# A change to a kernel

A Trainium2 kernel in raw Bass. Each change is traced through the code before it is run; then its result is given, and at the end why.

## The inputs

From the reference program:

~~~python
D_MODEL = 1024
BATCH = 1
SEQ = 128
DEPTH = 2
DEC_BATCH = 1
DEC_SEQ = 512
PAST_LEN = 128
GRID_W = 64
N_HEADS = 8
HEAD_DIM = 64
W_ATT = N_HEADS * HEAD_DIM
NA_ROWS = 8
NA_COLS = 16
NA_SPAN = 2 * NA_COLS
ROPE_BASE = 10000.0
Q_BLOCK = 128
W_CONV = 512
CONV_K = 31
W_POOL = 512
POOL_WINDOWS = (2, 4, 8, 16)
POOL_GROUP = W_POOL // len(POOL_WINDOWS)
W_SGU = 512
SGU_GROUPS = 4
SGU_GROUP_W = W_SGU // SGU_GROUPS
SGU_CHUNK = 128
N_BRANCH = 4
BRANCH_W = 512
N_EXPERTS = 16
EC_CAPACITY = 2
D_EXPERT = 1024
EPS = 1e-6
NEG_INF = -1e30
IN_SIZES = (W_ATT, W_ATT, W_ATT, 2 * W_CONV, W_POOL, W_SGU, W_SGU, N_BRANCH * D_MODEL)
D_IN = sum(IN_SIZES)
IN_SPLITS = tuple(int(s) for s in np.cumsum(IN_SIZES)[:-1])
kernel_name = "hybrid_diffusion_parallel_mixer_step"
_drawn_inputs = setup_inputs
def setup_inputs(seed: int = 0) -> dict:
    key = jax.random.key(seed)
    ks = iter(jax.random.split(key, 40))
    nrm = lambda shape, s: jax.random.normal(next(ks), shape, jnp.float32) * s
    D = D_MODEL
    return {
        'x_prompt': nrm((BATCH, SEQ, D), 1.0),
        'x_sample': nrm((DEC_BATCH, DEC_SEQ, D), 1.0),
        'cache_k': nrm((DEC_BATCH, DEPTH, N_HEADS, PAST_LEN, HEAD_DIM), 1.0),
        'cache_v': nrm((DEC_BATCH, DEPTH, N_HEADS, PAST_LEN, HEAD_DIM), 1.0),
        'c': nrm((DEC_BATCH, D), 1.0),
        'c_ctx': nrm((D,), 1.0),
        'w_ada': nrm((DEPTH, D, 6 * D), 0.5 * D ** -0.5),
        'b_ada': nrm((DEPTH, 6 * D), 0.02),
        'norm1_g': 1.0 + nrm((DEPTH, D), 0.02),
        'w_in': nrm((DEPTH, D, D_IN), D ** -0.5),
        'rpb': nrm((DEPTH, N_HEADS, 2 * NA_ROWS - 1, 2 * NA_COLS - 1), 0.1),
        'conv_w': nrm((DEPTH, CONV_K, W_CONV), CONV_K ** -0.5),
        'conv_b': nrm((DEPTH, W_CONV), 0.02),
        'conv_ln_g': 1.0 + nrm((DEPTH, W_CONV), 0.02),
        'conv_ln_b': nrm((DEPTH, W_CONV), 0.02),
        'pool_w': nrm((DEPTH, len(POOL_WINDOWS), POOL_GROUP, POOL_GROUP), POOL_GROUP ** -0.5),
        'pool_scale': 1.0 + nrm((DEPTH, W_POOL), 0.02),
        'sgu_ln_g': 1.0 + nrm((DEPTH, W_SGU), 0.02),
        'sgu_ln_b': nrm((DEPTH, W_SGU), 0.02),
        'sgu_w': nrm((DEPTH, SGU_GROUPS, SGU_CHUNK, SGU_CHUNK), SGU_CHUNK ** -0.5),
        'sgu_b': 1.0 + nrm((DEPTH, SGU_GROUPS, SGU_CHUNK), 0.02),
        'w_branch': nrm((DEPTH, N_BRANCH, BRANCH_W, D), BRANCH_W ** -0.5),
        'w_out': nrm((DEPTH, D, D), D ** -0.5),
        'norm2_g': 1.0 + nrm((DEPTH, D), 0.02),
        'w_router': nrm((DEPTH, D, N_EXPERTS), D ** -0.5),
        'w1': nrm((DEPTH, N_EXPERTS, D, D_EXPERT), D ** -0.5),
        'w3': nrm((DEPTH, N_EXPERTS, D, D_EXPERT), D ** -0.5),
        'w2': nrm((DEPTH, N_EXPERTS, D_EXPERT, D), D_EXPERT ** -0.5),
        'final_g': 1.0 + nrm((D,), 0.02),
    }
def setup_inputs(seed=0):
    import zlib
    import numpy as np
    out = dict(_drawn_inputs(seed))
    spreads = {}
    factors = {'cache_k': 3.915,
     'cache_v': 3.288,
     'norm1_g': 2.902,
     'rpb': 8.0,
     'conv_b': 7.116,
     'conv_ln_g': 8.0,
     'conv_ln_b': 21.395,
     'pool_scale': 8.0,
     'sgu_ln_g': 8.0,
     'sgu_ln_b': 8.0,
     'sgu_b': 8.0,
     'norm2_g': 6.863,
     'final_g': 7.448}
    for name, (base, spread) in spreads.items():
        noise = np.random.default_rng([zlib.crc32(name.encode()), seed]).standard_normal(out[name].shape)
        drawn = base * np.exp(spread * noise) if base else spread * noise
        out[name] = __import__('jax').numpy.asarray(drawn.astype(out[name].dtype))
    for name, factor in factors.items():
        out[name] = (out[name] * factor).astype(out[name].dtype)
    return out
~~~

## The kernel

This version passes the check below. Parts that the changes do not touch are left out, as marked.

~~~python
from contextlib import ExitStack
import numpy as np
import concourse.bass as bass
from concourse import mybir
F32 = mybir.dt.float32
U32 = mybir.dt.uint32
ALU = mybir.AluOpType
ACT = mybir.ActivationFunctionType
AX = mybir.AxisListType.X
P = 128
LAYERS = 2
D = 1024
KC = D // P
LAT, CTX = 512, 128
TOK = LAT + CTX
HALF = TOK // 2
TT = TOK // P
HEADS, HD = 8, 64
PAIRS = HEADS // 2
GRID_W, ROWS, COLS = 64, LAT // 64, 16
BW = 512
BC = BW // P
# ... lines 23 to 27 left out
PLEN = PPAD + LAT + PPAD + CTX + PPAD
PCTX = PPAD + LAT + PPAD
NE = 16
# ... lines 31 to 55 left out
for _l in range(LAYERS):
    _order = [("ada", _n) for _n in range(ADA_EARLY[0])] if _l == 0 else []
    for _name in PHASES:
        _n = ada_phase(_l, _name)
        _order += [(_name, 0)] + ([("ada", _n)] if _n is not None else [])
# ... lines 61 to 90 left out
PER_LAYER = dict(
    x_stored=16, x_back=16, params_in=16, cache_in=32, ffn_zeroed=32, pads_zero=1,
    tile_done=33, conv_sig=8, conv_in=8, pool_in=8, u_ready=4, zv_ready=5, q_in=8, k_in=8, v_in=8,
# ... lines 94 to 100 stand in the diff
    rows_turned=34, xs_parked=32, xs_ready=32, a_done=32, b_done=32, b_used=32, sil_ready=32, act_ready=32,
    y_done=32, y_copied=32, y_turned=32, y_scaled=33, ffn_in0=16, ffn_in1=16, ffn_turned=8, ffn_added=16)
# ... lines 103 to 111 left out
CON, NCON = _layout([("cos", LAT), ("sin", LAT), ("ident", P), ("ones", P), ("perm", P),
# ... lines 113 to 117 left out
def step_kernel(nc, a):
    with ExitStack() as ctx:
# ... lines 120 to 131 left out
        sq = sb("sq", 2 * 656)
        sig = sb("sig", 2 * TOK)
# ... lines 134 to 138 left out
        PS = [ctx.enter_context(nc.psum_tensor(f"ps{i}", [P, 2, 512], F32)) for i in range(4)]
# ... lines 140 to 145 left out
        ones, ident, perm = con("ones", P), con("ident", P), con("perm", P)
# ... lines 147 to 149 left out
        sq2 = sq[:, :].rearrange("p (b t) -> p b t", b=2)
        sig2 = sig[:, :].rearrange("p (b t) -> p b t", b=2)
        br_att = region_b[:, 0:2560].rearrange("p (c t) -> p c t", c=BC)
# ... lines 153 to 155 left out
        YP = CPAD + LAT + CPAD + CTX + CPAD
        ypad = region_b[:, 0:BC * YP].rearrange("p (b t) -> p b t", b=BC)
        vT = br_att
        ada_row = region_x[:, 0:1024].rearrange("p (b n) -> p b n", b=2)
        ada_row_next = region_b[:, 2048:3072].rearrange("p (b n) -> p b n", b=2)
        mod_next = sig[:, 0:96].rearrange("p (c g) -> p c g", g=2)
# ... lines 162 to 166 left out
        qs = region_m[:, 0:2560].rearrange("p (c t) -> p c t", c=PAIRS)
        q_rot = region_m[:, 2560:4608].rearrange("p (c t) -> p c t", c=PAIRS)
        kctx = region_m[:, 4608:5120].rearrange("p (c t) -> p c t", c=PAIRS)
        k_rot = region_r[:, 0:2048].rearrange("p (c t) -> p c t", c=PAIRS)
        val = region_r[:, 2048:4608].rearrange("p (t c) -> p t c", t=TT)
        ck = region_r[:, 4608:5120].rearrange("p (c t) -> p c t", c=PAIRS)
        cv = region_r[:, 5120:5632]
# ... lines 174 to 180 stand in the diff
        nmax, rsum, rinv = small[:, 0:2], small[:, 2:4], small[:, 4:6]
        stats6 = small[:, 8:38].rearrange("p (t s) -> p t s", t=TT)
        stats2 = small[:, 38:48].rearrange("p (t s) -> p t s", t=TT)
        vroot = small[:, 48:53]
        merged = region_x[:, :].rearrange("p (k t) -> p k t", k=KC)
        h_tok = region_x[:, :].rearrange("p (t d) -> p t d", t=TT)
# ... lines 187 to 200 left out
        aff = rstd[:, 0:80].rearrange("p (t e) -> p t e", t=TT)
# ... lines 202 to 208 left out
        stored, kv_stored, bias_in = sem("stored"), sem("kv_stored"), sem("bias_in")
# ... lines 210 to 223 left out
        S = {n: sem(n) for n in names}
# ... lines 225 to 231 left out
            def link(ins, name=own):
                eng.wait_ge(S[name], inc(ins, name))
            return link, inc
        def needs(eng, l):
            def need(name, n):
                eng.wait_ge(S[name], l * PER_LAYER[name] + n)
            return need
        @block.sync
        def _(sp):
            def load(n, src, turns=0):
                s = n % SLOTS
                sp.wait_ge(slot_used[s], first_in_slot(n) + 1 + turns)
                sp.dma_start(ring[:, s * 4096:(s + 1) * 4096], src).then_inc(slot_loaded[s], 16)
            sp.dma_start(region_m[:, :], a["x0"]).then_inc(start_in, 16)
            for slot in range(SLOTS):
                sp.sem_inc(slot_used[slot], 1)
# ... lines 248 to 267 left out
            sp.wait_ge(kv_stored, 2 * 16 * LAYERS)
        @block.tensor
        def _(pe):
# ... lines 271 to 284 left out
            def over_partitions(ps, total, ranges, done):
                for b, t0, t1 in ranges:
                    last = (pe.matmul if b else mm)(ps[:, b, 0:t1 - t0], ones, total[:, t0:t1], start=True, stop=True)
                last.then_inc(done, 1)
# ... lines 289 to 291 left out
            def layer(l):
# ... lines 293 to 312 left out
                def project(w, m, split):
                    ps = tile_slot()
                    for k in range(KC):
                        if tile[0] == 1:
                            pe.wait_ge(S["h_ready"], 2 * (KC * NORM_AT["in", l] + k + 1))
                        for b, t0, t1 in columns(split):
                            args = dict(start=k == 0, stop=k == KC - 1)
                            at = (ps[:, b, 0:t1 - t0], w[:, k, m * P:(m + 1) * P], h[:, k, t0:t1])
                            last = (pe.matmul if (k, b) == (KC - 1, 1) else mm)(*at, **args)
                    last.then_inc(S["tile_done"], 1)
                def ada_rows(l, n, ps):
# ... lines 324 to 326 left out
                    for k in range(KC):
                        g = k % 4
                        last = (pe.matmul if k == KC - 1 else mm)(
                            ps[32 * g:32 * (g + 1), 0, :], cond[:, 2 * k:2 * k + 32], w[:, k, :], start=k < 4,
                            stop=k >= 4, tile_position=(0, 32 * g))
                    last.then_inc(S["ada_rows"], 1)
                    read(BLOCK_AT[l]["ada", n])
                def ada_turn(l, n, ps, row):
                    pe.wait_ge(S["ada_row_in"], ADA_BLOCKS * l + n + 1)
                    for m in range(4):
                        last = pe.transpose(ps[:, 1, m * P:(m + 1) * P], row[:, n % 2, m * P:(m + 1) * P], ident)
                    last.then_inc(S["ada_turned"], 1)
# ... lines 339 to 365 left out
                for t in range(TT):
                    ps = tile_slot()
                    for k in range(KC):
                        last = (pe.matmul if k == KC - 1 else mm)(
                            ps[:, 0, :], h[:, k, t * P:(t + 1) * P], w[:, k, :], start=k == 0, stop=k == KC - 1)
                    last.then_inc(S["tile_done"], 1)
# ... lines 372 to 388 left out
                def turn(name, src, m, n):
# ... lines 390 to 392 left out
                    else:
                        need("pool_ready", 2 * BC)
                    pe.matmul(PS[3][:, n % 2, :], perm, src[:, m, 0:LAT], start=True,
                              stop=True).then_inc(S["turned"], 1)
                def turn_values():
                    need("v_in", 2 * PAIRS)
                    for t in range(TT):
                        if t < 2:
                            need("roped", 8)
                        else:
                            need("v_tok", t - 1)
                        for m in range(PAIRS):
                            last = pe.transpose(PS[3][:, t % 2, m * P:(m + 1) * P], vT[:, m, t * P:(t + 1) * P], ident)
                        last.then_inc(S["v_turned"], 1)
                def mix_tokens(g):
                    if g == 0:
                        need("v_tok", TT)
                        need("sgu_norm", TT)
                    else:
                        need("sgu_ready", g)
                    for t in range(TT):
                        last = pe.matmul(PS[3][:, t // 4, (t % 4) * P:(t % 4 + 1) * P],
                                         gv[:, t, g * P:(g + 1) * P], par("sgu_w", BW)[:, g * P:(g + 1) * P],
                                         start=True, stop=True)
                    last.then_inc(S["sgu_mixed"], 1)
                for phase in ("q", "k", "val"):
                    w = weights(block_at[phase, 0])
                    for m in range(PAIRS):
# ... lines 421 to 424 left out
                        elif phase == "k":
                            turn("q_in", qs, m, m)
                        else:
# ... lines 428 to 494 stand in the diff
                        if i:
                            need("gate_sig", 2 * i)
                        else:
                            need("v_in", 2 * PAIRS - 2)
                        for k in range(KC):
                            for b, t0, t1 in columns(split):
                                last = (pe.matmul if (k, b) == (KC - 1, 1) else mm)(
                                    PS[0][:, b, 0:t1 - t0], wg[:, k, (m % 4) * P:(m % 4 + 1) * P],
# ... lines 503 to 510 stand in the diff
                        if i:
                            need("br_used", i)
                        else:
                            need("v_in", 2 * PAIRS)
                        for k in range(BC):
                            for b, t0, t1 in columns(split):
                                rhs = src[:, k, CCTX:CLEN] if n == 1 and b else src[:, k, t0:t1]
                                last = (pe.matmul if (k, b) == (BC - 1, 1) else mm)(
                                    PS[1][:, b, 0:t1 - t0], wb[:, k, m * P:(m + 1) * P],
# ... lines 520 to 526 stand in the diff
                    read(base + 1)
                    read(base + 2)
                need("br_used", i)
                for m in range(KC):
# ... lines 531 to 533 left out
                    for k in range(KC):
                        for b, t0, t1 in columns("group"):
                            last = (pe.matmul if (k, b) == (KC - 1, 1) else mm)(
                                PS[m % 2][:, b, 0:t1 - t0], w[:, k, (m % 4) * P:(m % 4 + 1) * P],
                                merged[:, k, t0:t1], start=k == 0, stop=k == KC - 1)
                    last.then_inc(S["out_done"], 1)
                    if m % 4 == 3:
                        read(block_at["out", m // 4])
                def next_ada(*steps):
                    for step, n in steps:
                        if l + 1 == LAYERS:
                            return
                        if step == "rows":
# ... lines 547 to 551 left out
                next_ada(("rows", 0))
                norm_sum(("mix", l))
                next_ada(("turn", 0), ("rows", 1), ("turn", 1), ("rows", 2))
                for k in range(KC):
                    pe.wait_ge(S["h_ready"], 2 * (KC * NORM_AT["mix", l] + k + 1))
                    at = PAR["router"] + k * NE
                    grp = slice(32 * (k % 4), 32 * (k % 4) + 32)
                    for b, t0, t1 in columns("half"):
                        last = (mm if (k, b) < (KC - 1, 1) else pe.matmul)(
                            PS[3][grp, b, 0:HALF], params[:, at:at + 32], h[:, k, t0:t1], start=k < 4, stop=k >= 4,
                            tile_position=(0, grp.start))
                last.then_inc(S["logits"], 1)
                def turn_h2(t):
                    if t:
                        need("h2_tok", t)
                    for k in range(KC):
                        last = pe.transpose(PS[0][:, k // 4, (k % 4) * P:(k % 4 + 1) * P],
                                            h[:, k, t * P:(t + 1) * P], ident)
                    last.then_inc(S["h2_turned"], 1)
                turn_h2(0)
                need("logit_rows", 1)
                for t in range(TT):
                    last = pe.transpose(PS[2][:, t // 4, (t % 4) * P:(t % 4 + 1) * P],
                                        logit_row.rearrange("p b t -> p (b t)")[:, t * P:(t + 1) * P], ident)
                last.then_inc(S["logit_turned"], 1)
                next_ada(("turn", 2))
                need("aff_ready", 1)
                for t in range(TT):
                    last = pe.transpose(PS[2][0:NE, t // 4, (t % 4) * P:(t % 4 + 1) * P], aff[:, t, :], ident)
                last.then_inc(S["aff_turned"], 1)
# ... lines 582 to 590 left out
                pe.transpose(PS[3][0:CAP, 0, NE:2 * NE], best_at, ident[0:NE, 0:NE]).then_inc(S["best_turned"], 1)
# ... lines 592 to 598 left out
                def turn_rows(g, fetched, b=0):
                    pe.wait_ge(rows_in, l * (16 * FETCHES) + fetched * 16)
                    for k in range(4):
                        last = (pe.transpose if k == 3 else turn)(
                            PS[2][:, b, k * CAP:(k + 1) * CAP], xs_half[b][:, k * P:(k + 1) * P], ident[0:CAP, 0:CAP])
                    last.then_inc(S["rows_turned"], 1)
                def turn_y(j):
                    need("y_copied", j + 1)
                    need("y_scaled", j + 1)
                    for k in range(4):
                        last = (pe.transpose if k == 3 else turn)(
                            yt_ps[0:CAP, k * P:(k + 1) * P], yT[:, k, :], ident)
                    last.then_inc(S["y_turned"], 1)
# ... lines 612 to 652 left out
                for k in range(KC):
# ... lines 654 to 657 left out
                    for t in range(TT):
                        last = pe.transpose(PS[k % 2][:, t // 4, (t % 4) * P:(t % 4 + 1) * P],
                                            ffn_tok[:, t, k * P:(k + 1) * P], ident)
                    last.then_inc(S["ffn_turned"], 1)
# ... lines 662 to 667 left out
        def _(sc):
# ... lines 669 to 673 left out
            def square(key, k, src, n):
# ... lines 675 to 677 left out
                sc.activation(dst, src, ACT.Square).then_inc(S["squared"], 1)
            def root(var, ap):
                sc.wait_ge(S["var_ready"], var)
                sc.activation(ap, ap, ACT.Sqrt).then_inc(S["root_ready"], 1)
            def modulate(l, norm):
                at = KC * NORM_AT["mix" if norm else "in", l]
                sc.wait_ge(S["mod_ready"], 2 * l + norm + 1)
                for k in range(KC):
                    sc.wait_ge(S["xr_ready"], at + k + 1)
                    for g, (t0, t1) in enumerate(((0, LAT), (LAT, TOK))):
                        sc.activation(h[:, k, t0:t1], h[:, k, t0:t1], ACT.Identity,
                                      scale=msc[:, norm, k, g:g + 1],
                                      bias=mod3[:, 24 * norm + k, g:g + 1]).then_inc(S["h_ready"], 1)
            def ada_rows_in(l, n, ps, row):
                sc.wait_ge(S["ada_rows"], ADA_BLOCKS * l + n + 1)
                sc.activation(row[:, n % 2, :], ps[:, 0, :], ACT.Copy).then_inc(S["ada_row_in"], 1)
            def ada_parts_in(l, n, ps):
# ... lines 695 to 697 left out
                sc.activation(ada_part, ps[:, 1, :].rearrange("p (m g c) -> p m g c", m=4, g=4)[:, :, :, 0:2],
                              ACT.Copy).then_inc(S["ada_part_in"], 1)
            def layer(l):
# ... lines 701 to 743 left out
                for g in range(BC):
                    ps = tile_of("pool", g)
                    sc.activation(zp[:, g, PPAD:PPAD + LAT], ps[:, 0, :], ACT.Copy).then_inc(S["pool_in"], 1)
                    sc.activation(zp[:, g, PCTX:PCTX + CTX], ps[:, 1, 0:CTX], ACT.Copy).then_inc(S["pool_in"], 1)
# ... lines 748 to 753 left out
                sc.dma_start(ck, a["ck"][l]).then_inc(S["cache_in"], 16)
                sc.dma_start(cv, a["cv"][l]).then_inc(S["cache_in"], 16)
# ... lines 756 to 769 left out
                def pool_out(g):
                    need("poolw_done", g + 1)
                    for b, t0, t1 in ((0, 0, LAT), (1, LAT, TOK)):
                        sc.activation(br_pool[:, g, t0:t1], PS[3][:, b, 0:t1 - t0], ACT.Copy,
                                      scale=par("pool_scale", BC)[:, g:g + 1]).then_inc(S["pool_ready"], 1)
                def by_group(phase, m, dst, ctx_dst, scale, name):
                    ps = tile_of(phase, m)
                    sc.activation(group_major(dst), in_rows(ps[:, 0, :]), ACT.Copy, scale=scale).then_inc(S[name], 1)
                    sc.activation(ctx_dst, ps[:, 1, 0:CTX], ACT.Copy, scale=scale).then_inc(S[name], 1)
                    ada_between(phase, m)
                need("x_stored", 16)
                for m in range(PAIRS):
                    by_group("q", m, qs[:, m, 0:LAT], qs[:, m, LAT:TOK], HD ** -0.5, "q_in")
                    if m == 1:
                        root(3 * l + 2, vroot)
                        for c in range(BC):
                            need("conv_norm", 2 + c + 1)
                            sc.activation(br_conv[:, c, 0:CLEN], br_conv[:, c, 0:CLEN], ACT.Silu,
                                          scale=par("conv_g", BC)[:, c:c + 1],
                                          bias=par("conv_beta", BC)[:, c:c + 1]).then_inc(S["conv_ready"], 1)
                    pool_out(m)
                for m in range(PAIRS):
                    by_group("k", m, k_rot[:, m, :], kctx[:, m, :], 1.0, "k_in")
                for m in range(PAIRS):
                    by_group("val", m, vT[:, m, 0:LAT], vT[:, m, LAT:TOK], 1.0, "v_in")
# ... lines 795 to 812 stand in the diff
                        need("o_done", len(units))
                        sc.wait_ge(kv_stored, l * 32 + 32)
                        need("x_stored", 16)
                        sc.dma_start(region_m[:, :], a["x_store"]).then_inc(S["x_back"], 16)
                    for m in range(KC):
# ... lines 818 to 824 left out
                                sc.activation(gate[:, t0:t1], PS[0][:, b, 0:t1 - t0],
                                              ACT.Sigmoid).then_inc(S["gate_sig"], 1)
# ... lines 827 to 841 stand in the diff
                    square(("mix", l), k, x[:, k, :], TOK)
                if l + 1 < LAYERS:
# ... lines 844 to 851 left out
                sc.activation(logit_row, PS[3][:, :, 0:HALF], ACT.Copy).then_inc(S["logit_rows"], 1)
# ... lines 853 to 856 left out
                sc.activation(aff, aff, ACT.Exp).then_inc(S["aff_exp"], 1)
                need("aff_turned", 1)
                sc.activation(affT[:, 0:LAT], PS[2][0:NE, 0, :], ACT.Copy).then_inc(S["aff_copied"], 1)
                sc.activation(affT[:, LAT:TOK], PS[2][0:NE, 1, 0:CTX], ACT.Copy).then_inc(S["aff_copied"], 1)
                def h_rows_out(t):
                    need("h2_turned", t + 1)
                    sc.activation(h_tok[:, t, :].rearrange("p (b d) -> p b d", b=2), PS[0][:, :, :],
                                  ACT.Copy).then_inc(S["h2_tok"], 1)
# ... lines 865 to 911 left out
        def _(v):
# ... lines 913 to 934 left out
            def layer(l):
# ... lines 936 to 983 left out
                for t in range(TT):
# ... lines 985 to 989 left out
                link(v.reciprocal(vroot, vroot))
                for t in range(TT):
# ... lines 992 to 995 left out
                def rope(n, src, dst, m, name):
                    need(name, 2 * (m + 1))
                    need("turned", n + 1)
                    link(v.tensor_tensor(sig[:, 0:LAT], PS[3][:, n % 2, :], sinT, ALU.mult))
                    link(v.tensor_tensor(dst[:, m, :], src[:, m, 0:LAT], cosT, ALU.mult))
                    link(v.tensor_tensor(dst[:, m, :], dst[:, m, :], sig[:, 0:LAT], ALU.add), "roped")
                for m in range(PAIRS):
                    rope(m, qs, q_rot, m, "q_in")
                for m in range(PAIRS):
                    rope(4 + m, k_rot, k_rot, m, "k_in")
                for t in range(TT):
                    need("v_turned", t + 1)
                    v.tensor_copy(val[:, t, :], PS[3][:, t % 2, :]).then_inc(S["v_tok"], 1)
                modulation(l, 1, "g2", mod3)
                def gate_tokens(g):
                    need("sgu_mixed", g + 1)
                    sb_row = par("sgu_b", BW)[:, g * P:(g + 1) * P]
                    need("u_ready", g + 1)
                    link(v.tensor_tensor(mixed[:, 0:LAT].rearrange("p (t q) -> p t q", t=4),
                                         PS[3][:, 0, :].rearrange("p (t q) -> p t q", t=4),
                                         sb_row.unsqueeze(1).broadcast_to([P, 4, P]), ALU.add))
# ... lines 1017 to 1062 stand in the diff
                        dst = merged[:, m, :] if o == 0 else gate
                        if n == 1:
                            link(v.tensor_tensor(dst[:, 0:LAT], ps[:, 0, :], gate[:, 0:LAT], ALU.mult))
                            link(v.tensor_tensor(dst[:, LAT:TOK], ps[:, 1, 0:CTX], gate[:, LAT:TOK], ALU.mult))
                        else:
                            link(v.tensor_tensor(dst.rearrange("p (b t) -> p b t", b=2), ps[:, :, 0:HALF],
                                                 gate.rearrange("p (b t) -> p b t", b=2), ALU.mult),
                                 "dve_step" if o else "br_used")
# ... lines 1071 to 1077 stand in the diff
                        yield v.scalar_tensor_tensor(x[:, m, t0:t1], ps[:, b, 0:t1 - t0], mod3[:, gate + m, g:g + 1],
                                                     x[:, m, t0:t1], ALU.mult, ALU.add)
# ... lines 1080 to 1090 left out
                by_grp = PS[2][:, :, :].rearrange("p b n -> p (b n)")[:, 0:TOK]\
                    .rearrange("p (t g s) -> p t s g", t=TT, g=4)[:, :, 0:NE, :]
                link(v.tensor_reduce(aff, by_grp, AX, ALU.add))
                link(v.tensor_reduce(rt_max, aff, AX, ALU.max))
                link(v.tensor_tensor(aff, aff, rt_max.unsqueeze(2).broadcast_to([P, TT, NE]), ALU.subtract), "logit_sub")
                need("aff_exp", 1)
                link(v.tensor_reduce(rt_sum, aff, AX, ALU.add))
                link(v.reciprocal(rt_sum, rt_sum))
                link(v.tensor_tensor(aff, aff, rt_sum.unsqueeze(2).broadcast_to([P, TT, NE]), ALU.mult), "aff_ready")
                need("aff_copied", 2)
                link(v.tensor_copy(affW, affT))
                for c0, t0, t1, cap in ((0, 0, LAT, CAPL), (CAPL, LAT, TOK, CAPC)):
                    for c in range(c0, c0 + cap, 8):
                        link(v.max(best[:, c:c + 8], affW[:, t0:t1]))
                        link(v.max_index(best_raw[:, c:c + 8], best[:, c:c + 8], affW[:, t0:t1]))
                        if c + 8 < c0 + cap:
# ... lines 1107 to 1164 left out
        def _(g):
# ... lines 1166 to 1173 left out
            def layer(l):
# ... lines 1175 to 1185 left out
                for c in range(BC):
# ... lines 1187 to 1191 left out
                    src, width = zp[:, c, :], PLEN
                    for d in range(c + 1):
                        dst = (psum_a, psum_b)[d % 2]
                        width -= 1 << d
                        link(g.tensor_tensor(dst[:, 0:width], src[:, 0:width], src[:, 1 << d:(1 << d) + width], ALU.add))
                        src = dst
                    off = PPAD - w // 2
                    edge = con("edge", 64)[:, c * 16:(c + 1) * 16]
                    for t0, n in ((0, LAT), (PCTX - PPAD, CTX)):
                        for e, at in enumerate((off + t0, off + t0 + n - 8)):
                            link(g.tensor_tensor(src[:, at:at + 8], src[:, at:at + 8], edge[:, e * 8:(e + 1) * 8], ALU.mult))
                    n = PLEN - 2 * PPAD
                    link(g.tensor_scalar(src[:, off:off + n], src[:, off:off + n], 1.0 / w, None, ALU.mult))
                    link(g.tensor_tensor(zp[:, c, PPAD:PPAD + n], src[:, off:off + n], zp[:, c, PPAD:PPAD + n],
# ... lines 1206 to 1209 left out
                g.memset(prob[:, :, 0:64], 0.0).then_inc(S["prob_pad"], 1)
                mask = con("mask", 96).rearrange("p (v s) -> p v s", v=3)
                for head in range(HEADS):
                    if head:
                        need("bias_built", 3 * head)
# ... lines 1215 to 1221 stand in the diff
                            bias_m[:, head % 2, var, :].rearrange("p (g r j) -> p g r j", g=4, r=ROWS),
                            bias_w[:, :, at:at + 32].rearrange("p r (g j) -> p g r j", g=4),
                            mask[:, var, :].rearrange("p (g j) -> p g j", g=4).unsqueeze(2).broadcast_to([P, 4, ROWS, 8]),
                            ALU.add).then_inc(S["bias_built"], 1)
# ... lines 1226 to 1229 left out
                need("h2_stored", 16 * TT)
# ... lines 1231 to 1253 left out
                    add_rows(j)
            for l in range(LAYERS):
# ... lines 1256 to 1264 stand in the diff
    if cb in (0, 3):
        first = span_start(cb) // COLS
        return [(64, P, first), (192, P, first + 1), (320, P, "cache")]
    first = (span_start(cb) - 8) // COLS
    return [(0, P, first), (128, P, first + 1), (320, P, "cache"), (256, 64, first + 2)]
def _constants():
    half, nf = HD // 2, HD // 4
# ... lines 1272 to 1274 left out
    cos, sin = np.zeros((HD, LAT), np.float32), np.zeros((HD, LAT), np.float32)
    perm = np.zeros((P, P), np.float32)
    for part, pos in ((0, tok // GRID_W), (1, tok % GRID_W)):
        ang = (pos[:, None].astype(np.float32) * inv[None, :]).astype(np.float32)
        for s in range(2):
            rows = slice(part * half + s * nf, part * half + (s + 1) * nf)
            cos[rows] = np.cos(ang).T
            sin[rows] = np.sin(ang).T * (1 if s else -1)
# ... lines 1283 to 1287 left out
    for var, cb in enumerate((0, 1, 3)):
        col = cb * COLS + qcol
        start = np.clip(col - COLS // 2, 0, GRID_W - COLS)
        key = span_start(cb) + np.arange(32)
        ok = (key[None] >= start[:, None]) & (key[None] < start[:, None] + COLS)
        mask[:, var] = np.where(ok, 0.0, NEG)
# ... lines 1294 to 1304 left out
def _blocks(w, cols=512):
# ... lines 1306 to 1312 left out
def kernel(**inputs):
# ... lines 1314 to 1316 left out
    L = LAYERS
# ... lines 1318 to 1360 left out
    bias = wide[:, :, at_row[:, :, None], at_col[:, None, :]]
# ... lines 1362 to 1384 left out
    new_v = r["out_new_v"].reshape(L, CTX, HEADS, HD).transpose(0, 2, 1, 3)[None]
    return (np.ascontiguousarray(y[LAT:][None]), np.ascontiguousarray(y[:LAT][None]),
            np.ascontiguousarray(new_k), np.ascontiguousarray(new_v))
~~~

## The check

Each version is built for the chip and then run in the instruction-level simulator with its race detector on. The run must end, and the outputs must be finite and agree with the reference within bounds. A version can fail by a data race, a semaphore race, a deadlock, NaN or inf, wrong values, a read of memory that it has not written, or a refusal by the build. The simulator fills memory that was never written with NaN and refuses most reads of bytes that still belong to an earlier tile. The race detector takes semaphore waits and drains, with what follows from them, as order. Queue order serves between TensorE's matmuls and transposes, except in the row-tile case below; on another engine it does not order a compute instruction's write after an earlier compute instruction's read, whatever the distance. It also counts as data races, when nothing orders them, two engines on one PSUM bank and 32-partition quadrant, reads included; two matmuls from different row tiles of one tiling mode into one bank and quadrant; and two Pool instructions in which different Q7 cores both read or both write the same 16 partitions, the cores being counted from each operand's start partition. A wait on an engine's compute instruction covers its earlier compute instructions. Most reads of SBUF or PSUM bytes last written under another tensor's name are refused, padding included.

## Change 1, to the kernel above

~~~diff
--- before.py
+++ after.py
@@ -94,7 +94,7 @@
     conv_summed=1, conv_mean=1, conv_centred=8, conv_var=1, conv_norm=6, conv_ready=4,
     pool_d=4, poolw_done=4, pool_ready=8, sgu_norm=5, sgu_mixed=4, sgu_ready=4, turned=8, roped=8,
     v_turned=5, v_tok=5, prob_pad=1, bias_built=24,
-    s_done=40, s_ready=40, p_exp=40, p_norm=40, p_turned=40, pt_ready=40, o_done=40, o_ready=8,
+    s_done=20, s_ready=40, p_exp=40, p_norm=40, p_turned=40, pt_ready=40, o_done=20, o_ready=8,
     gate_done=32, gate_sig=64, br_done=32, br_used=32, out_done=8, x_mixed=16,
     logits=1, logit_rows=1, logit_turned=1, logit_sub=1, aff_exp=1, aff_ready=1, aff_turned=1, aff_copied=2,
     best_found=1, best_turned=1, slot_ready=1, h2_turned=5, h2_tok=5, h2_stored=80,
@@ -174,7 +174,8 @@
         bias_m = region_r[:, 5632:7168].rearrange("p (b v s) -> p b v s", b=2, v=3)
         bias_w = rstd[:, 0:ROWS * WIDE].rearrange("p (r s) -> p r s", r=ROWS)
         prob = sq[:, 0:2 * 448].rearrange("p (b s) -> p b s", b=2)
-        prob_t = sig[:, TOK:TOK + 512]
+        prob_t = [[sig[:, TOK + c * P:TOK + (c + 1) * P] for c in range(4)],
+                  [sq[:, 896 + c * P:896 + (c + 1) * P] for c in range(3)] + [sig[:, TOK + 512:TOK + 640]]]
         gate = sig[:, 0:TOK]
         gv = region_x[:, 2560:5120].rearrange("p (t c) -> p t c", t=TT)
         mixed = region_x[:, 1920:2560]
@@ -428,67 +429,74 @@
                             turn("k_in", k_rot, m, 4 + m)
                     read(block_at[phase, 0])
                 units = attention_units()
+                pair_scores = PS[2][:, 0, :], PS[3][:, 1, :]
                 def scores(u):
-                    head, cb = units[u]
-                    hb, m = (head % 2) * HD, head // 2
+                    m, cb = units[u]
                     if u:
-                        need("s_ready", u)
+                        need("s_ready", 2 * u)
                     else:
                         need("cache_in", 32)
-                    ps = PS[2][:, 0, :]
+                        need("sgu_ready", BC)
+                    if u >= 6 and cb == 1:
+                        need("o_ready", 2 * m)
+                    rows = [slice(hb * HD, (hb + 1) * HD) for hb in range(2)]
                     if cb is None:
-                        pe.matmul(ps[:, 256:384], qs[hb:hb + HD, m, LAT:TOK], kctx[hb:hb + HD, m, :],
-                                  start=True, stop=True).then_inc(S["s_done"], 1)
+                        for hb in range(2):
+                            last = pe.matmul(pair_scores[hb][:, 256:384], qs[rows[hb], m, LAT:TOK], kctx[rows[hb], m, :],
+                                             start=True, stop=True)
+                        last.then_inc(S["s_done"], 1)
                         return
                     s0 = span_start(cb) * ROWS
-                    pe.matmul(ps[:, 0:256], q_rot[hb:hb + HD, m, cb * P:(cb + 1) * P],
-                              k_rot[hb:hb + HD, m, s0:s0 + 256], start=True, stop=True)
-                    pe.matmul(ps[:, 256:384], qs[hb:hb + HD, m, cb * P:(cb + 1) * P], ck[hb:hb + HD, m, :],
-                              start=True, stop=True).then_inc(S["s_done"], 1)
-                def turn_probs(u):
-                    need("p_norm", u + 1)
-                    if u:
-                        need("pt_ready", u)
+                    for hb in range(2):
+                        pe.matmul(pair_scores[hb][:, 0:256], q_rot[rows[hb], m, cb * P:(cb + 1) * P],
+                                  k_rot[rows[hb], m, s0:s0 + 256], start=True, stop=True)
+                    for hb in range(2):
+                        last = pe.matmul(pair_scores[hb][:, 256:384], qs[rows[hb], m, cb * P:(cb + 1) * P],
+                                         ck[rows[hb], m, :], start=True, stop=True)
+                    last.then_inc(S["s_done"], 1)
+                def turn_probs(u, hb):
+                    need("p_norm", 2 * u + hb + 1)
+                    if u or hb:
+                        need("pt_ready", 2 * u + hb)
                     for i, (c0, _, _) in enumerate(key_chunks(units[u][1])):
-                        last = pe.transpose(PS[2][:, 1, i * P:(i + 1) * P], prob[:, u % 2, c0:c0 + P], ident)
+                        last = pe.transpose(PS[2][:, 1, i * P:(i + 1) * P], prob[:, hb, c0:c0 + P], ident)
                     last.then_inc(S["p_turned"], 1)
                 def weigh_values(u):
-                    head, cb = units[u]
-                    hb, m = (head % 2) * HD, head // 2
-                    need("pt_ready", u + 1)
-                    if u == 0:
-                        need("sgu_ready", BC)
-                    elif hb == 0 and cb == 0:
+                    m, cb = units[u]
+                    need("pt_ready", 2 * u + 2)
+                    if u and cb == 0:
                         need("o_ready", 2 * m)
+                    if cb is None and m + 1 < PAIRS:
+                        need("s_ready", 2 * u + 3)
                     chunks = key_chunks(cb)
-                    out = PS[3][hb:hb + HD, 1, 0:P] if cb is None else \
-                        PS[3][hb:hb + HD, 0, cb * P:(cb + 1) * P]
                     for i, (_, n, src) in enumerate(chunks):
-                        v = val[0:n, src, head * HD:(head + 1) * HD] if src != "cache" else \
-                            cv[:, head * HD:(head + 1) * HD]
-                        last = pe.matmul(out, v, prob_t[0:n, i * P:(i + 1) * P], start=i == 0,
-                                         stop=i == len(chunks) - 1)
+                        for hb in range(2):
+                            rows, cols = slice(hb * HD, (hb + 1) * HD), slice((2 * m + hb) * HD, (2 * m + hb + 1) * HD)
+                            out = PS[2][rows, 0, 384:512] if cb is None else PS[3][rows, 0, cb * P:(cb + 1) * P]
+                            v = val[0:n, src, cols] if src != "cache" else cv[:, cols]
+                            last = pe.matmul(out, v, prob_t[hb][i][0:n, :], start=i == 0, stop=i == len(chunks) - 1)
                     last.then_inc(S["o_done"], 1)
-                def between(slot):
-                    if slot == 0:
-                        turn_values()
-                    elif slot <= BC:
-                        mix_tokens(slot - 1)
-                    else:
-                        u = slot - ATT_SLOT
-                        if u < len(units):
-                            scores(u)
-                        if 2 <= u < len(units) + 2:
-                            weigh_values(u - 2)
-                        if 1 <= u < len(units) + 1:
-                            turn_probs(u - 1)
+                def after_gate(i):
+                    if i <= 2:
+                        turn_values() if i == 0 else mix_tokens(2 * i - 1)
+                        return
+                    if 4 <= i < len(units) + 4:
+                        weigh_values(i - 4)
+                    if i < len(units) + 3:
+                        turn_probs(i - 3, 0)
+                def after_branch(i):
+                    if i < 2:
+                        mix_tokens(2 * i)
+                        return
+                    if 3 <= i < len(units) + 3:
+                        turn_probs(i - 3, 1)
+                    if i < len(units) + 2:
+                        scores(i - 2)
                 i = 0
                 for o, n in enumerate(GATE_ORDER):
                     base = block_at["gate", 2 * n]
                     split = "group" if n == 1 else "half"
                     src = {0: br_att, 1: br_conv, 2: br_pool, 3: br_sgu}[n]
-                    need(*{0: ("o_ready", 2 * PAIRS), 1: ("conv_ready", BC),
-                           2: ("pool_ready", 2 * BC), 3: ("sgu_ready", BC)}[n])
                     for m in range(KC):
                         if m % 4 == 0:
                             wg = weights(base + (2 if m else 0))
@@ -503,8 +511,10 @@
                                     h[:, k, t0:t1], start=k == 0, stop=k == KC - 1)
                         last.then_inc(S["gate_done"], 1)
                         if n:
-                            between(2 * i)
+                            after_gate(i)
                         if m == 0:
+                            need(*{0: ("o_ready", 2 * PAIRS), 1: ("conv_ready", BC),
+                                   2: ("pool_ready", 2 * BC), 3: ("sgu_ready", BC)}[n])
                             weights(base + 1)
                             s = (base + 1) % SLOTS
                             wb = ring[:, s * 4096:(s + 1) * 4096].rearrange("p (k n) -> p k n", k=BC)
@@ -520,7 +530,7 @@
                                     rhs, start=k == 0, stop=k == BC - 1)
                         last.then_inc(S["br_done"], 1)
                         if n:
-                            between(2 * i + 1)
+                            after_branch(i)
                         i += 1
                         if m == 3:
                             read(base)
@@ -795,18 +805,23 @@
                 need("k_in", 2 * PAIRS)
                 sc.dma_start(a["new_k"][l], kctx).then_inc(kv_stored, 16)
                 units = attention_units()
-                def exp_scores(u):
-                    need("s_ready", u + 1)
+                def exp_scores(u, hb):
+                    need("s_ready", 2 * u + hb + 1)
                     lo = 320 if units[u][1] is None else 64
-                    sc.activation(prob[:, u % 2, lo:448], prob[:, u % 2, lo:448], ACT.Exp,
-                                  bias=nmax[:, u % 2:u % 2 + 1], accum_out=rsum[:, u % 2:u % 2 + 1]).then_inc(S["p_exp"], 1)
-                def copy_turned(u):
-                    chunks = key_chunks(units[u][1])
-                    need("p_turned", u + 1)
+                    sc.activation(prob[:, hb, lo:448], prob[:, hb, lo:448], ACT.Exp,
+                                  bias=nmax[:, hb:hb + 1], accum_out=rsum[:, hb:hb + 1]).then_inc(S["p_exp"], 1)
+                def copy_turned(u, hb):
+                    n = len(key_chunks(units[u][1]))
+                    need("p_turned", 2 * u + hb + 1)
                     if u:
                         need("o_done", u)
-                    sc.activation(prob_t[:, 0:len(chunks) * P], PS[2][:, 1, 0:len(chunks) * P],
-                                  ACT.Copy).then_inc(S["pt_ready"], 1)
+                    if hb == 0:
+                        sc.activation(sig[:, TOK:TOK + n * P], PS[2][:, 1, 0:n * P], ACT.Copy).then_inc(S["pt_ready"], 1)
+                        return
+                    if n == 4:
+                        sc.activation(prob_t[1][3], PS[2][:, 1, 3 * P:4 * P], ACT.Copy)
+                    n = min(n, 3)
+                    sc.activation(sq[:, 896:896 + n * P], PS[2][:, 1, 0:n * P], ACT.Copy).then_inc(S["pt_ready"], 1)
                 i = 0
                 for n in GATE_ORDER:
                     if n == 0:
@@ -827,15 +842,15 @@
                         else:
                             sc.activation(gate.rearrange("p (b t) -> p b t", b=2), PS[0][:, :, 0:HALF],
                                           ACT.Sigmoid).then_inc(S["gate_sig"], 2)
-                        for slot in (2 * i, 2 * i + 1):
-                            u = slot - ATT_SLOT
-                            if slot == 1:
-                                need("v_tok", TT)
-                                sc.dma_start(a["new_v"][l], val[:, 4, :]).then_inc(kv_stored, 16)
-                            if n and 0 <= u < len(units):
-                                exp_scores(u)
-                            if n and 1 <= u < len(units) + 1:
-                                copy_turned(u - 1)
+                        if i == 0:
+                            need("v_tok", TT)
+                            sc.dma_start(a["new_v"][l], val[:, 4, :]).then_inc(kv_stored, 16)
+                        if n and 3 <= i < len(units) + 3:
+                            copy_turned(i - 3, 0)
+                            copy_turned(i - 3, 1)
+                        if n and 2 <= i < len(units) + 2:
+                            exp_scores(i - 2, 0)
+                            exp_scores(i - 2, 1)
                         i += 1
                 for k in range(KC):
                     need("x_mixed", 2 * (k + 1))
@@ -1017,46 +1032,53 @@
                     link(v.tensor_tensor(mixed[:, LAT:TOK], PS[3][:, 1, 0:CTX], sb_row, ALU.add))
                     link(v.tensor_tensor(br_sgu[:, g, :], br_sgu[:, g, :], mixed, ALU.mult), "sgu_ready")
                 units = attention_units()
-                def biased(u):
-                    head, cb = units[u]
+                pair_scores = PS[2][:, 0, :], PS[3][:, 1, :]
+                def biased(u, hb):
+                    m, cb = units[u]
                     need("s_done", u + 1)
-                    ps, pr = PS[2][:, 0, :], prob[:, u % 2, :]
-                    if u >= 2:
-                        need("p_turned", u - 1)
+                    ps, pr = pair_scores[hb], prob[:, hb, :]
+                    if u:
+                        need("p_turned", 2 * u + hb - 1)
                     if cb is not None:
-                        need("bias_built", 3 * (head + 1))
-                        var = bias_m[:, head % 2, (0, 1, 1, 2)[cb], :]
+                        need("bias_built", 3 * (2 * m + hb + 1))
+                        var = bias_m[:, hb, (0, 1, 1, 2)[cb], :]
                         link(v.tensor_tensor(pr[:, 64:320], ps[:, 0:256], var, ALU.add))
                     link(v.tensor_copy(pr[:, 320:448], ps[:, 256:384]))
                     lo = 320 if cb is None else 64
-                    v.tensor_reduce(nmax[:, u % 2:u % 2 + 1], pr[:, lo:448], AX, ALU.max, negate=True)\
+                    v.tensor_reduce(nmax[:, hb:hb + 1], pr[:, lo:448], AX, ALU.max, negate=True)\
                         .then_inc(S["s_ready"], 1)
-                def normed(u):
+                def normed(u, hb):
                     lo = 320 if units[u][1] is None else 64
-                    need("p_exp", u + 1)
-                    link(v.reciprocal(rinv[:, u % 2:u % 2 + 1], rsum[:, u % 2:u % 2 + 1]))
-                    v.tensor_scalar(prob[:, u % 2, lo:448], prob[:, u % 2, lo:448], rinv[:, u % 2:u % 2 + 1], None,
+                    need("p_exp", 2 * u + hb + 1)
+                    link(v.reciprocal(rinv[:, hb:hb + 1], rsum[:, hb:hb + 1]))
+                    v.tensor_scalar(prob[:, hb, lo:448], prob[:, hb, lo:448], rinv[:, hb:hb + 1], None,
                                     ALU.mult).then_inc(S["p_norm"], 1)
                 def attended(m):
-                    need("o_done", 10 * (m + 1))
+                    need("o_done", 5 * (m + 1))
                     v.tensor_copy(in_rows(br_att[:, m, 0:LAT]), group_major(PS[3][:, 0, :])).then_inc(S["o_ready"], 1)
-                    v.tensor_copy(br_att[:, m, LAT:TOK], PS[3][:, 1, 0:CTX]).then_inc(S["o_ready"], 1)
-                def between(slot):
-                    if 1 <= slot <= BC:
-                        gate_tokens(slot - 1)
-                    u = slot - ATT_SLOT
+                    v.tensor_copy(br_att[:, m, LAT:TOK], PS[2][:, 0, 384:512]).then_inc(S["o_ready"], 1)
+                def after_gate(i):
+                    if 1 <= i <= 2:
+                        gate_tokens(2 * i - 1)
+                    if i >= 8 and i % 5 == 3:
+                        attended((i - 8) // 5)
+                def after_branch(i):
+                    if i < 2:
+                        gate_tokens(2 * i)
+                        return
+                    u = i - 2
                     if u == 0:
                         need("prob_pad", 1)
-                    if 0 <= u < len(units):
-                        biased(u)
-                        normed(u)
-                    if u >= 11 and (u - 11) % 10 == 0 and u <= len(units) + 1:
-                        attended((u - 11) // 10)
+                    if u < len(units):
+                        for hb in range(2):
+                            biased(u, hb)
+                        for hb in range(2):
+                            normed(u, hb)
                 i = 0
                 for o, n in enumerate(GATE_ORDER):
                     for m in range(KC):
-                        if n and i:
-                            between(2 * i)
+                        if n:
+                            after_gate(i)
                         need("gate_sig", 2 * (i + 1))
                         need("br_done", i + 1)
                         ps = PS[1]
@@ -1071,7 +1093,7 @@
                         if o:
                             link(v.tensor_tensor(merged[:, m, :], merged[:, m, :], gate, ALU.add), "br_used")
                         if n:
-                            between(2 * i + 1)
+                            after_branch(i)
                         i += 1
                 def add_gated(m, ps, gate):
                     for g, (b, t0, t1) in enumerate(((0, 0, LAT), (1, LAT, TOK))):
@@ -1215,7 +1237,7 @@
                     g.dma_start(bias_w, a["bias"][l, head]).then_inc(bias_in, 16)
                     g.wait_ge(bias_in, l * (16 * HEADS) + 16 * (head + 1))
                     if head >= 2:
-                        need("s_ready", 5 * (head - 1))
+                        need("s_ready", 10 * (head // 2) - 3 + head % 2)
                     for var in range(3):
                         at = WIDE // 3 - 8 * var
                         g.tensor_tensor(
@@ -1256,9 +1278,8 @@
                 layer(l)
 def span_start(cb):
     return min(max(cb * COLS - COLS // 2, 0), GRID_W - 2 * COLS)
-ATT_SLOT = 1 + BC
 def attention_units():
-    return [(head, cb) for head in range(HEADS) for cb in (0, 1, 2, 3, None)]
+    return [(pair, cb) for pair in range(PAIRS) for cb in (0, 1, 2, 3, None)]
 def key_chunks(cb):
     if cb is None:
         return [(320, P, 4)]
~~~

### Trace

1. Hunks in order.
   - `PER_LAYER`: `s_done` and `o_done` go from 40 to 20.
   - `prob_t` becomes two lists of four 128-column pieces, in `sig[640:1280]` and `sq[896:1280]`.
   - PE: a unit is a head pair. Scores go to `PS[2]` bank 0 and `PS[3]` bank 1, the context output to `PS[2][...,0,384:512]`. `between` becomes `after_gate`/`after_branch`, and the source `need` moves below the gate matmuls.
   - ACT: `exp_scores` and `copy_turned` take `(u, hb)`; the loop runs on `i`.
   - DVE: `biased`, `normed` and `attended` are rewritten and rescheduled.
   - Pool: new `s_ready` threshold for `bias_m` reuse.
   - Helpers: `ATT_SLOT` goes and units become 4 × 5 = 20.

2. Counts. `scores` increments `s_done` once per unit (20), and `weigh_values` does the same for `o_done` (20). `s_ready`, `p_exp`, `p_norm`, `p_turned` and `pt_ready` fire per head: 40 each. `o_ready` is 2 × 4 = 8. The constants agree, and `need("o_done", len(units))` asks for 20.

3. Space. `sig` has 2·640 = 1280 columns, and `prob_t[1][3]` is 1152:1280. `sq` has 1312; `prob` ends at 896 and `prob_t[1][2]` at 1280. `gate` is `sig[0:640]`. Nothing overlaps.
   Could an earlier reader of `sq[896:1280]` still be running at `copy_turned(0,1)`? It waits for `p_turned` 2, which covers earlier PE reads. Behind that stand `s_ready` for DVE and `bias_built` for Pool's earlier instructions. The later `square(("mix", l), ...)` waits for `x_mixed`, which follows all the PE value matmuls.

4. Moved `need`. Does the branch matmul still wait? The `need` precedes `weights(base + 1)` and the branch loop, so yes. At i=0 the gate still waits for `v_in` 6; those ACT increments follow the Silu and `pool_out` instructions in ACT's program. The gate reads `h`, not the branch source.

5. First trips.
   - i=0: PE `turn_values`, branch, `mix_tokens(0)`; DVE `gate_tokens(0)` after its branch product.
   - i=1: PE mixes 1 and 2; DVE `gate_tokens(1)`, then (2).
   - i=2: PE `mix_tokens(3)`; DVE `gate_tokens(3)` in `after_gate(2)`, giving `sgu_ready` 4.
   - PE `after_branch(2)`: `scores(0)` needs `sgu_ready` 4, so the last DVE reads of both `PS[3]` banks are complete before `PS[3]` bank 1 is written.
   - `mixed` is `region_x[1920:2560]`, which is `merged[:, 3]`, first written at i=3. `gv` starts at `merged[:, 4]`. Both uses are finished.

6. Pipeline at i=2 to 4. ACT i=2: sigmoid, then `exp_scores(0, ·)` on `s_ready` 1 and 2. DVE `after_branch(2)` runs both `biased`, then both `normed`. PE i=3: `turn_probs(0,0)` needs `p_norm` 1; after the branch, `turn_probs(0,1)` needs `p_norm` 2 and `pt_ready` 1, which ACT i=3 supplies from `copy_turned(0,0)`. Then `scores(1)` needs `s_ready` 2. PE i=4: `weigh_values(0)` needs `pt_ready` 2. No cycle appears.

7. Middle trip, i=7 and 8, where unit 4 (context) meets unit 5.
   - i=7 on PE: `weigh_values(3)`, `turn_probs(4,0)`, branch, `turn_probs(4,1)`, `scores(5)`.
   - ACT i=7: copies (4,0) and (4,1) after `o_done` 4, then exp(5).
   - DVE `after_branch(7)`: `biased(5,0)` needs `p_turned` 9 and `biased(5,1)` 10; both come from PE before `scores(5)`.
   - PE `after_gate(8)`: `weigh_values(4)` writes `PS[2]` bank 0, where DVE reads unit 5's head-0 scores. Is that a bank conflict? `need("s_ready", 2 * u + 3)` is 11, exactly `biased(5,0)`, whose PSUM reads are linked before the reduce that signals. Head 1 is read from `PS[3]` bank 1, another bank.

8. Next writer of `PS[2]` bank 0. `scores(6)` comes at `after_branch(8)` with cb 1 and m=1; it waits for `o_ready` 2, issued by `attended(0)` in DVE `after_gate(8)` once `o_done` 5 is in. `scores(11)` and `scores(16)` wait for 4 and 6 from `attended` at i=13 and 18. `weigh_values(5)` at i=9 waits for `o_ready` 2 before overwriting `PS[3]` bank 0. The waits are matched and acyclic.

9. PSUM bits. Does interleaving the two heads' groups spoil accumulation in `PS[3]` bank 0? The heads write partitions 0:64 and 64:128, different quadrants. The Trainium skill's PSUM page states that the first matmul of a group clears bits per bank and written quadrant, so the groups are independent. The context output has one chunk, start and stop together. Its clear in `PS[2]` bank 0 touches bits only, and the scores there are finished single matmuls.

10. Row tiles. Head 0 scores come from rows 0:64 into `PS[2]` bank 0, head 1 from rows 64:128 into `PS[3]` bank 1. The two row tiles never share a bank. The 64-key value chunk uses `val[0:64]` for both heads, so one row tile. The full-height context output is separated from the half-height scores by `s_ready` 11 on one side and `o_ready` on the other.

11. Buffer reuse per head. `biased(u,hb)` overwrites `prob[hb]` after `p_turned` 2u+hb-1, which is the turn of (u-1,hb). That same wait covers the earlier read of `rinv[hb]`. `nmax[hb]` was read by an exp already awaited in `normed(u-1,hb)`. `rsum[hb]` is rewritten by ACT after `s_ready`, later than the linked reciprocal. `prob_t` is rewritten after `o_done` u, so after `weigh_values(u-1)`.
   In `copy_turned(u,1)` with n=4, the first activation has no increment. The second one's `pt_ready` covers it, by the check's rule on earlier instructions of an engine.

12. Chunk contents. cb 1 and 2 give chunks 0, 128, 320, 256, with index 3 in the `sig` tail. For head 1, ACT copies piece 3, then `min(n, 3)` pieces to `sq`, matching `prob_t[1]`. Columns 0:64 of both `prob` halves are zeroed by the Pool memset awaited through `prob_pad`.

13. Pool. Head 2 waits for 10·1-3 = 7, which is (unit 3, head 0); head 3 for 8; head 4 for 17, which is (8,0). Each is the last `bias_m` read of the previous pair. Unit 5 waits for `bias_built` 9 and 12, which need only `s_ready` 7 and 8: no cycle.

14. Last trips. `scores(19)` at i=21; `turn_probs(19, ·)` at i=22; `weigh_values(19)` and `attended(3)` at i=23, with `o_done` 20. `weigh_values(19)` omits the `s_ready` wait, but `pt_ready` 40 already follows both reads of unit 19. At i=24 the branch needs `o_ready` 8, so later users of `PS[2]` and `PS[3]` come after `attended(3)`. The first tile slots and the lines between `gate_done` and the sigmoid are left out; the diff does not change them.

15. Weighing. No fault survives. The riskiest new access is the context output placed in `PS[2]` bank 0 beside live scores, closed by `need("s_ready", 2 * u + 3)` before it and `need("o_ready", 2 * m)` in `scores` after it. The remaining risk is an unseen user of `sq` or of an old count. The forecast is a pass.

Verdict before the run: it passes the check (chance of passing: 86 in 100).

### Result

The version passed the check. It also gave the right result on a Trainium2 chip.

## Why change 1 passed

A near version failed with a data race:

~~~text
PsumBankConflict: PSUM bank conflict (core 0): PE WRITE(ps2) and the earlier DVE READ(ps2) both use PSUM bank 4, partitions 0-31, and nothing orders them: the earlier instruction is DVE instruction #301 and engine PE is only synchronized with DVE instructions through #298.
Prior Instruction I-9153 : DVE TensorCopy wait:S[dve_step]>=205 out=[dt.float32@sq_set+320:[[1312, 128], [1, 128]]] in=[dt.float32@ps2_set+256:[[1024, 128], [1, 128]]]  update:S[dve_step]++1
[cut]
~~~

From that version to this one:

~~~diff
--- before.py
+++ after.py
@@ -438,4 +438,6 @@
                         need("cache_in", 32)
                         need("sgu_ready", BC)
+                    if u >= 6 and cb == 1:
+                        need("o_ready", 2 * m)
                     rows = [slice(hb * HD, (hb + 1) * HD) for hb in range(2)]
                     if cb is None:
@@ -465,4 +467,6 @@
                     if u and cb == 0:
                         need("o_ready", 2 * m)
+                    if cb is None and m + 1 < PAIRS:
+                        need("s_ready", 2 * u + 3)
                     chunks = key_chunks(cb)
                     for i, (_, n, src) in enumerate(chunks):
~~~

The delicate place is `PS[2]` bank 0. `weigh_values` writes the context output into columns 384:512 through `PS[2][rows, 0, 384:512]`, while DVE may still be reading the next unit's head-0 scores there. The case of unit 4: `scores(5)` is issued at i=7 and `weigh_values(4)` at i=8. The change adds `need("s_ready", 2 * u + 3)`, 11 here. That is the reduce of `biased(5,0)`, which comes after that head's two PSUM reads.

The near version lacks this line. Its message names a DVE TensorCopy from `ps2_set+256` to `sq_set+320`: that is `link(v.tensor_copy(pr[:, 320:448], ps[:, 256:384]))` for head 0. The PE write is likely `weigh_values(4)`. PE had seen DVE only through #298, likely the last `normed` of unit 4, and the copy is #301.

The other added lines, `if u >= 6 and cb == 1:` with `need("o_ready", 2 * m)`, guard the opposite order: `scores(6)` must follow the read of the context output by `attended(0)`. Their absence alone was not run.

The rule is stated by the check and the message: two engines on one PSUM bank and quadrant need an order, disjoint columns notwithstanding. The Trainium skill's PSUM page says the same of the chip.

The trace in hindsight. The forecast was right. Step 7 decided it: it found the meeting of `weigh_values(4)` with unit 5's scores and closed it with `s_ready` 11, the wait whose absence the near run shows. Step 8 closed the return direction with `o_ready` 2, 4 and 6 for `scores(6)`, `scores(11)` and `scores(16)`. Recounted: `p_turned` 9 and 10, the Pool thresholds 7, 8 and 17, and `attended` at i=8, 13, 18 and 23 all agree.

Step 14 rested in part on left-out lines, the first tile slots and the lines before the sigmoid. The pass settles that, and step 15's doubt about an unseen user of `sq` or of an old count, for the simulator; the separate chip run gave the right result.

To carry over. When a matmul output moves into unused columns of a PSUM bank that another engine still reads, check a wait in both directions: the new write after the reads of the neighbouring data, and the next writer of that bank after the read of the new data.
